# A change to a kernel

A Trainium2 kernel in Tile. Each change is traced through the code before it is run; then its result is given, and at the end why.

## The inputs

From the reference program:

~~~python
D_MODEL = 2048
BATCH = 1
SEQ = 256
DEPTH = 1
CHUNK = 64
EPS = 1e-6
MIX_WIDTH = D_MODEL
SSD_HEAD_DIM = 64
SSD_INNER = MIX_WIDTH // 2
SSD_HEADS = SSD_INNER // SSD_HEAD_DIM
SSD_GROUPS = 2
SSD_STATE = 128
SSD_CONV = 4
SSD_CONV_DIM = SSD_INNER + 2 * SSD_GROUPS * SSD_STATE
FOX_HEAD_DIM = 64
FOX_INNER = MIX_WIDTH - SSD_INNER
FOX_HEADS = FOX_INNER // FOX_HEAD_DIM
Q_BLOCK = 128
PEER_HEADS = 8
PEER_N_KEYS = 128
PEER_N_EXPERTS = PEER_N_KEYS * PEER_N_KEYS
PEER_KEY_DIM = 256
PEER_TOPK = 16
PEER_TOKEN_BLOCK = 128
IN_SPLITS = (SSD_INNER, SSD_CONV_DIM, SSD_HEADS, FOX_INNER, FOX_INNER, FOX_INNER, FOX_HEADS)
IN_PROJ_DIM = sum(IN_SPLITS)
N_MEM = 256
HEAD_DIM = 128
N_ATTN_HEADS = 8
ATTN_WIDTH = N_ATTN_HEADS * HEAD_DIM
CONV_CH = D_MODEL // 2
MIX_WIDTH_2 = ATTN_WIDTH + CONV_CH
IN_WIDTH = 3 * ATTN_WIDTH + 2 * CONV_CH
CONV_K = 31
MOBA_BLOCK = 256
MOBA_TOPK = 3
Q_CHUNK = 64
N_BUCKETS = 32
MAX_DISTANCE = 2048
N_CROSS_HEADS = 4
CROSS_HEAD_DIM = 128
def setup_inputs(seed=0):
    out = dict(first_inputs(seed))
    for name, value in second_inputs(seed + 1).items():
        if name != "x":
            out[name + "_2"] = value
    return out
def setup_inputs(seed=0):
    import zlib
    import numpy as np
    out = dict(_drawn_inputs(seed))
    spreads = {}
    factors = {'g_mix_2': 5.426,
     'conv_b_2': 3.152,
     'conv_ln_g_2': 5.822,
     'conv_ln_b_2': 6.466,
     'g_cross_2': 8.0,
     'g_mem_2': 8.0,
     'g_mlp_2': 9.465,
     'g_final_2': 7.911}
    for name, (base, spread) in spreads.items():
        noise = np.random.default_rng([zlib.crc32(name.encode()), seed]).standard_normal(out[name].shape)
        drawn = base * np.exp(spread * noise) if base else spread * noise
        out[name] = __import__('jax').numpy.asarray(drawn.astype(out[name].dtype))
    for name, factor in factors.items():
        out[name] = (out[name] * factor).astype(out[name].dtype)
    return out
~~~

## The kernel

This version passes the check below. Parts that the changes do not touch are left out, as marked.

~~~python
import math
from collections import deque
from contextlib import ExitStack
import numpy as np
import concourse.bass as bass
from concourse import mybir
F32 = mybir.dt.float32
F32R = mybir.dt.float32r
F16 = mybir.dt.float16
U32 = mybir.dt.uint32
AF = mybir.ActivationFunctionType
OP = mybir.AluOpType
AX = mybir.AxisListType
PSUM = bass.MemoryType.PSUM
DRAM = bass.MemoryType.DRAM
P = 128
T = 256
D = 2048
KD = D // P
EPS = 1e-6
NEG = -1e30
GSCALE = 2.0 ** 15
VEC = {}
# ... lines 24 to 31 left out
NVEC = _o
CON = {}
# ... lines 34 to 40 left out
NCON = _o
def build(tc, A, out):
# ... lines 43 to 45 left out
    with es:
        const = es.enter_context(tc.tile_pool(name="const", bufs=1))
        main = es.enter_context(tc.tile_pool(name="main", bufs=1))
        wp = es.enter_context(tc.tile_pool(name="wstream", bufs=3))
        ps = es.enter_context(tc.tile_pool(name="psum", bufs=2, space=PSUM))
        dram = es.enter_context(tc.tile_pool(name="dram", bufs=1, space=DRAM))
        lanes = [deque(), deque()]
        turn = [0]
        def later(gen, lane=0):
            lanes[lane].append(gen)
        def step(n=1):
            while n and (lanes[0] or lanes[1]):
                turn[0] ^= 1
                lane = lanes[turn[0]]
                if lane:
                    if next(lane[0], lanes) is lanes:
                        lane.popleft()
                    else:
                        n -= 1
        def drain():
            step(-1)
        def load_w(src, kt=4, n=512):
            raw = wp.tile([P, 4, 512], F32, name="raw", bufs=3)
            nc.sync.dma_start(raw[:, :kt, :n], src)
            return raw
        share, count = [0], [0]
        def split_w(raw, k0, kt=2, n=512):
            hi = wp.tile([P, 2, 512], F32R, name="whi", bufs=3)
            lo = wp.tile([P, 2, 512], F32R, name="wlo", bufs=3)
            nc.scalar.copy(hi[:, :kt, :n], raw[:, k0 : k0 + kt, :n])
            count[0] += 1
            eng = nc.gpsimd if share[0] and count[0] % share[0] == 0 else nc.vector
            eng.tensor_sub(
                lo[:, :kt, :n], raw[:, k0 : k0 + kt, :n], hi[:, :kt, :n].bitcast(F32)
            )
            return hi, lo
        def gemm_block(xh, xl, ks, src, evac, rate=2):
            acc = [ps.tile([P, 512], F32, name="acc%d" % t) for t in range(2)]
            n = len(ks)
            for g in range(0, n, 4):
                raw = load_w(src(g // 4))
                for k0 in range(0, 4, 2):
                    hi, lo = split_w(raw, k0)
                    for k in range(2):
                        kk = ks[g + k0 + k]
                        first = g + k0 + k == 0
                        last = g + k0 + k == n - 1
                        for t in range(2):
                            tsl = slice(t * P, t * P + P)
                            mm(acc[t], xh[:, kk, tsl], hi[:, k], start=first, stop=False)
                            mm(acc[t], xh[:, kk, tsl], lo[:, k], start=False, stop=False)
                            mm(acc[t], xl[:, kk, tsl], hi[:, k], start=False, stop=last)
                step(rate)
            evac(acc)
        def new_hT():
            h = main.tile([P, KD, T], F32R, name="hTh", tag="hTh", bufs=2)
            l = main.tile([P, KD, T], F32R, name="hTl", tag="hTl", bufs=2)
            return h, l
        def scratch(shape, tag):
            return main.tile(shape, F32, name="scr", tag=tag, bufs=2)
        def tp_tile():
            return ps.tile([P, 512], F32, name="tp")
        def mm_tile():
            return ps.tile([P, 512], F32, name="mm")
        def tpose(src, ncols=2):
            tp = tp_tile().rearrange("p (c t) -> p c t", c=2)
            for c in range(ncols):
                for t in range(2):
                    nc.tensor.transpose(tp[:, c, t * P : t * P + P], src(c, t), ident)
            return tp
        def split_x(h, l, c0, tp, n=2, g=None):
            if g is None:
                nc.scalar.copy(h[:, c0 : c0 + n], tp[:, :n])
                nc.vector.tensor_sub(l[:, c0 : c0 + n], tp[:, :n], h[:, c0 : c0 + n].bitcast(F32))
                return
            for c in range(n):
                s = g[:, c0 + c : c0 + c + 1]
                nc.scalar.activation(h[:, c0 + c], tp[:, c], AF.Copy, scale=s)
                nc.vector.scalar_tensor_tensor(
                    l[:, c0 + c], tp[:, c], s, h[:, c0 + c].bitcast(F32), OP.mult, OP.subtract
                )
        def transpose_block(h, l, x, nb, g, gc0=0):
            for c2 in range(0, 4, 2):
                c = nb * 4 + c2
                tp = tpose(lambda j, t: x[:, t, (c + j) * P : (c + j + 1) * P])
                split_x(h, l, c, tp, g=g)
        def rstd_of(ss, n, name, extra=None):
            tot = main.tile([P, 2], F32, name="rtot", bufs=2)
            nc.vector.tensor_reduce(tot, ss, AX.X, OP.add)
            if extra is not None:
                nc.vector.tensor_mul(tot, tot, extra)
            nc.scalar.activation(tot, tot, AF.Sqrt, bias=epsc, scale=1.0 / n)
            r = main.tile([P, 2], F32, name=name, bufs=1)
            nc.vector.reciprocal(r, tot)
            return r
        def sq_sum(x, acc_col, n=512):
            junk = main.tile([P, 512], F16, name="junk", bufs=1)
            nc.scalar.activation(junk[:, :n], x, AF.Square, accum_out=acc_col)
        con = const.tile([P, NCON], F32)
        vec = const.tile([P, NVEC], F32)
        nc.sync.dma_start(vec, A["vecs"])
        C = {n: con[:, a:b] for n, (a, b) in CON.items()}
        V = {n: vec[:, a:b] for n, (a, b) in VEC.items()}
        ident = C["ident"]
        epsc = const.tile([P, 1], F32)
# ... lines 151 to 155 left out
def phase_pool(tc, name, right=False):
    kw = {"side": "right" if tc.default_side == "left" else "left"} if right else {}
    return tc.tile_pool(name=name, bufs=1, reuse_waits="tile", **kw)
class NS:
    def __init__(self, d):
        self.__dict__.update(d)
def bc(ap, shape):
    return ap.to_broadcast(shape)
def front(env):
    z = NS(env)
    nc, ps, main, wp, A, tc, mm = z.nc, z.ps, z.main, z.wp, z.A, z.tc, z.mm
    V, C, ident = z.V, z.C, z.ident
    es2 = ExitStack()
    fp = es2.enter_context(phase_pool(tc, "fox", True))
    with phase_pool(tc, "ssd", True) as sp:
        xh, xl = z.new_hT()
        xT = z.scratch([P, KD, T], "hTh")
        def load_x(g):
            gs = slice(4 * g, 4 * g + 4)
            nc.sync.dma_start(xT[:, gs], A["xT"][:, gs])
            for k in range(4 * g, 4 * g + 4):
                s = V["ln1"][:, k : k + 1]
                nc.scalar.activation(xh[:, k], xT[:, k], AF.Copy, scale=s)
                nc.vector.scalar_tensor_tensor(
                    xl[:, k], xT[:, k], s, xh[:, k].bitcast(F32), OP.mult, OP.subtract
                )
        def src(nb):
            return lambda g: A["w_in"][nb, g]
        def src0(g):
            load_x(g)
            return A["w_in"][0, g]
        pre0 = []
        def evac0(acc):
            nc.sync.dma_start(z.con, A["cons"])
            for t in range(2):
                xr = z.load_w(A["x"][:, t].rearrange("p (a b) -> p a b", b=512))
                for b in range(4):
                    z.sq_sum(xr[:, b], ss[:, t, b : b + 1])
            pre0.extend(acc)
        ss = main.tile([P, 2, 4], F32, name="ss", bufs=2)
        z.gemm_block(xh, xl, range(16), src0, evac0)
        r = z.rstd_of(ss, D, "rstd1")
        r8 = main.tile([P, 2], F32, name="rstd1q")
# ... lines 199 to 201 left out
        cat = fp.tile([P, 2, 32], F32)
        dt = sp.tile([P, 2, 16], F32)
        acc = z.mm_tile()
        for k0 in range(0, 16, 8):
            wh = wp.tile([P, 2, 512], F32R, name="whi", bufs=3)
            wl = wp.tile([P, 2, 512], F32R, name="wlo", bufs=3)
            wd = wdt[:, 0, k0 * 32 : k0 * 32 + 256].rearrange("p (k n) -> p k n", n=32)
            v = lambda a, j: a.rearrange("p a (k j n) -> p (a k) j n", j=4, n=32)[:, :, j]
            for j in range(4):
                nc.scalar.copy(v(wh, j), wd)
# ... lines 212 to 218 left out
        dT = sp.tile([32, T], F32)
# ... lines 220 to 227 left out
        cum = fp.tile([P, 2, 32], F32)
        acT = sp.tile([16, T], F32)
        cfT = fp.tile([16, T], F32)
        ea = sp.tile([P, 16], F32)
        def decays():
            cat2 = cat.rearrange("p a b -> p (a b)")
            e = sp.tile([P, 64], F32)
            s = sp.tile([P, 64], F32)
            s2 = sp.tile([P, 64], F32)
            pl = sp.tile([P, 64], F32)
# ... lines 238 to 254 left out
            Ae = sp.tile([P, 16], F32)
# ... lines 256 to 261 left out
            for t in range(2):
                o = t * 32
                mm(pc[:, o : o + 16], C["tri"], cat[:, t, :16], start=True, stop=True)
                mm(pc[:, o + 16 : o + 32], C["tri"], cat[:, t, 16:32], start=True, stop=t == 0)
                if t:
                    mm(pc[:, o + 16 : o + 32], C["ones"], cat[:, 0, 16:32], start=False, stop=True)
            nc.vector.tensor_copy(cum.rearrange("p a b -> p (a b)"), pc[:, :64])
            pc = z.mm_tile()
            for t in range(2):
                mm(pc[:16, t * P : t * P + P], cat[:, t, :16], C["tri"], start=True, stop=True)
                o = T + t * P
                mm(pc[:16, o : o + P], cat[:, t, 16:32], C["tri"], start=True, stop=t == 0)
                if t:
                    mm(pc[:16, o : o + P], cat[:, 0, 16:32], C["ones"], start=False, stop=True)
            nc.vector.tensor_copy(acT, pc[:16, :T])
            nc.vector.tensor_scalar_mul(cfT, pc[:16, T:], -1.0)
            nc.scalar.activation(ea, cum[:, 1, :16], AF.Exp)
            yield
        cv = sp.tile([P, 12, T], F32)
        def conv(nb, sb):
            for c2 in range(0, 4, 2):
                tp = z.tpose(lambda j, t: sb[:, t, (c2 + j) * P : (c2 + j + 1) * P])
                for j in range(2):
                    ch = nb * 4 + c2 + j
# ... lines 286 to 298 left out
        def evac_xbc(nb):
            def f(acc):
                sb = fp.tile([P, 2, 512], F32, name="pre", bufs=2)
                for t in range(2):
                    nc.scalar.activation(sb[:, t], acc[t], AF.Copy, scale=r[:, t : t + 1])
                z.later(conv(nb, sb))
            return f
        evac_xbc(0)(pre0)
        z.later(decays())
        for nb in range(1, 3):
            z.gemm_block(xh, xl, range(16), src(nb), evac_xbc(nb))
        sz = sp.tile([P, 2, 1024], F32)
        def evac_z(nb):
            def f(acc):
                for t in range(2):
                    nc.scalar.activation(
                        sz[:, t, nb * 512 : nb * 512 + 512], acc[t], AF.Silu, scale=r[:, t : t + 1]
                    )
            return f
        for nb in range(2):
            z.gemm_block(xh, xl, range(16), src(3 + nb), evac_z(nb))
        def ssd():
            xs = sp.tile([P, 2, 1024], F32)
            xdt = sp.tile([P, 2, 1024], F32)
# ... lines 323 to 335 left out
            Bt = sp.tile([P, 2, P], F32)
# ... lines 337 to 340 left out
            cb = sp.tile([P, 2, 2, P], F32)
            pc = z.mm_tile()
            for g in range(2):
                for t in range(2):
                    tsl = slice(t * P, t * P + P)
                    o = (g * 2 + t) * P
                    mm(pc[:, o : o + P], cv[:, 8 + g, tsl], cv[:, 10 + g, tsl], start=True, stop=True)
            nc.vector.tensor_copy(cb.rearrange("p a b c -> p (a b c)"), pc)
            ssg = sp.tile([P, 2, 2], F32)
            yield
            for g in range(2):
                gs = slice(g * 512, g * 512 + 512)
                py = [z.mm_tile() for t in range(2)]
                st = sp.tile([P, 512], F32, name="st", bufs=1)
                for hq in range(2):
                    L = sp.tile([P, 4, 2, P], F32, name="L", bufs=2)
                    h0 = g * 8 + hq * 4
                    for hh in range(0, 4, 2):
                        pr = z.tp_tile()
                        for j in range(2):
                            h = h0 + hh + j
                            mm(pr[:, j * T : j * T + T], ident[:16, h : h + 1].to_broadcast([16, P]), acT, start=True, stop=True)
                        for j in range(2):
                            h = h0 + hh + j
# ... lines 365 to 373 left out
                    xd = sp.tile([P, 4, 64], F32, name="xd", bufs=2)
# ... lines 375 to 379 left out
                    pst = z.tp_tile()
                    mm(pst[:, :T], Bt[:, g], xd.rearrange("p h d -> p (h d)"), start=True, stop=True)
                    nc.scalar.copy(st[:, hq * T : hq * T + T], pst[:, :T])
                    yield
# ... lines 384 to 391 left out
                    for t in range(2):
                        for hh in range(4):
                            c = (hq * 4 + hh) * 64
                            mm(py[t][:, c : c + 64], L[:, hh, t], xdt[:, t, g * 512 + c : g * 512 + c + 64], start=True, stop=True)
                po = z.tp_tile()
                mm(po, cv[:, 10 + g, P:], st, start=True, stop=True)
                for t in range(2):
                    yy = xs[:, t, gs]
# ... lines 400 to 405 left out
                    if t:
                        yo = sp.tile([P, 8, 64], F32, name="yo")
# ... lines 408 to 416 left out
            rg = sp.tile([P, 2, 2], F32)
# ... lines 418 to 423 left out
            for c in range(0, 8, 2):
                tp = z.tpose(lambda j, t: xs[:, t, (c + j) * P : (c + j + 1) * P])
                z.split_x(mh, ml, c, tp, g=V["ssd_norm"])
                yield
        z.later(ssd())
        def tposed(pool, sb, name):
            o = pool.tile([P, 4, T], F32, name=name)
            for c2 in range(0, 4, 2):
                tp = z.tpose(lambda j, t: sb[:, t, (c2 + j) * P : (c2 + j + 1) * P])
                nc.scalar.copy(o[:, c2 : c2 + 2], tp)
            return o
        def qkv(half, pool):
            sb = {}
            def evac(n):
                def f(acc):
                    if n == "v":
                        sb[n] = pool.tile([P, 2, 512], F32, name="v_f")
                    else:
                        sb[n] = fp.tile([P, 2, 512], F32, name="pre", bufs=2)
                    rr = r8 if n == "q" else r
                    for t in range(2):
                        nc.scalar.activation(sb[n][:, t], acc[t], AF.Copy, scale=rr[:, t : t + 1])
                    if n != "v":
                        sb[n] = tposed(pool, sb[n], n + "T")
                return f
            for i, n in enumerate("qkv"):
                z.gemm_block(xh, xl, range(16), src(5 + 3 * half + i), evac(n))
            return half, sb["q"], sb["k"], sb["v"]
        def heads(half, qT, kT, v):
            for pr in range(4):
                for j in range(2):
# ... lines 455 to 457 left out
                    for t in range(2):
                        o, n = t * P, (t + 1) * P
                        mm(sc[:, o : o + n], qT[hp, pr, t * P : t * P + P], kT[hp, pr, :n], start=True, stop=False)
                        mm(sc[:, o : o + n], ident[:16, h : h + 1].to_broadcast([16, P]), cfT[:, :n], start=False, stop=True)
                    s = softmax_causal(
                        z, fp, sc,
                        lambda t: (cum[:, t, 16 + h : 17 + h], OP.add, C["mask_qk"][:, P * (1 - t) :]),
                    )
                    yield
# ... lines 467 to 473 left out
    xp = z.es.enter_context(tc.tile_pool(name="xp", bufs=1))
    x = xp.tile([P, 2, D], F32, name="x")
    nc.sync.dma_start(x, A["x"])
    env["x"] = x
    z.later(heads(*args))
    f2 = es2.enter_context(phase_pool(tc, "fox2", True))
    args = qkv(1, f2)
    z.drain()
    z.later(heads(*args))
    def res(nb, ss=None):
        sl = slice(nb * 512, nb * 512 + 512)
        def f(acc):
            for t in range(2):
                nc.vector.tensor_add(x[:, t, sl], acc[t], x[:, t, sl])
                if ss is not None:
                    z.sq_sum(x[:, t, sl], ss[:, t, nb : nb + 1])
        return f
    env["res"] = res
    for nb in range(4):
        z.gemm_block(mh, ml, range(8), lambda g: A["w_out"][nb, g], res(nb))
    z.drain()
    ss2 = main.tile([P, 2, 4], F32, name="ss", bufs=2)
    th, tl = z.new_hT()
    for nb in range(4):
        z.gemm_block(mh, ml, range(8, 16), lambda g: A["w_out"][nb, 2 + g], res(nb, ss2))
        z.transpose_block(th, tl, x, nb, V["ln2"])
    env["th"], env["tl"] = th, tl
    env["r2"] = z.rstd_of(ss2, D, "rstd2")
    es2.close()
def softmax_causal(z, pool, sc, bias):
    nc = z.nc
    s = pool.tile([P, 384], F32, name="s_att", bufs=3)
    mx = pool.tile([P, 2], F32, name="mx_att", bufs=2)
    sm = pool.tile([P, 2], F32, name="sm_att", bufs=2)
    for t in range(2):
        sl = slice(t * P, t * P + (t + 1) * P)
        scal, op, b = bias(t)
        nc.vector.scalar_tensor_tensor(s[:, sl], sc[:, sl], scal, b, op, OP.add)
        nc.vector.tensor_reduce(mx[:, t : t + 1], s[:, sl], AX.X, OP.max, negate=True)
        nc.scalar.activation(s[:, sl], s[:, sl], AF.Exp, bias=mx[:, t : t + 1], accum_out=sm[:, t : t + 1])
    nc.vector.reciprocal(sm, sm)
    for t in range(2):
        sl = slice(t * P, t * P + (t + 1) * P)
        nc.vector.tensor_scalar_mul(s[:, sl], s[:, sl], sm[:, t : t + 1])
    return s
def attend(z, pool, s, v, vs):
    nc = z.nc
    tp = z.tp_tile()
    for j in range(3):
        nc.tensor.transpose(tp[:, j * P : j * P + P], s[:, j * P : j * P + P], z.ident)
    pt = pool.tile([P, 384], F32, name="pt_att", bufs=2)
    nc.scalar.copy(pt, tp[:, :384])
    po = z.mm_tile()
    z.mm(po[:, :T], v[:, 0, vs], pt[:, :T], start=True, stop=False)
    z.mm(po[:, P:T], v[:, 1, vs], pt[:, T:384], start=False, stop=True)
    return po
def peer(env):
    z = NS(env)
    nc, ps, main, wp, A, tc, mm = z.nc, z.ps, z.main, z.wp, z.A, z.tc, z.mm
    V, C, ident, x, r2 = z.V, z.C, z.ident, z.x, z.r2
    th, tl = z.th, z.tl
    TB = 8
    NC = 32
    es2 = ExitStack()
    rp = es2.enter_context(phase_pool(tc, "route", True))
    with phase_pool(tc, "peer") as pp:
        gsel = pp.tile([P, 2, P], F32)
        i1s = pp.tile([P, 2, P], F32)
        i2s = pp.tile([P, 2, P], F32)
        sall = z.scratch([P, 2, 16, P], "hTh")
        scr = z.scratch([P, 4, 4 * T], "hTl")
        k12s = scr[:, 2].rearrange("p (a b c) -> p a b c", a=2, b=4)
        def scores(nb):
            def f(acc):
                k12 = k12s[:, nb % 2]
                nc.sync.dma_start(k12, A["k12"][:, nb * 4 : nb * 4 + 4])
                sb = scr[:, 0].rearrange("p (t c) -> p t c", t=2)
                for t in range(2):
                    nc.scalar.activation(sb[:, t], acc[t], AF.Copy, scale=r2[:, t : t + 1])
                qT = scr[:, 1].rearrange("p (c t) -> p c t", c=4)
                for c2 in range(0, 4, 2):
                    tp = z.tpose(lambda j, t: sb[:, t, (c2 + j) * P : (c2 + j + 1) * P])
                    nc.scalar.copy(qT[:, c2 : c2 + 2], tp)
                for t in range(2):
                    pc = z.mm_tile()
                    for j in range(4):
                        mm(pc[:, j * P : j * P + P], qT[:, j, t * P : t * P + P], k12[:, j], start=True, stop=True)
                    nc.scalar.copy(sall[:, t, nb * 4 : nb * 4 + 4].rearrange("p a b -> p (a b)"), pc)
            return f
        def top16(src, vals, idx):
            n = src.shape[-1]
            tmp = scr[:, 3, 0:T]
            nc.vector.max(vals[:, 0:8], src)
            nc.vector.max_index(idx[:, 0:8], vals[:, 0:8], src)
            nc.vector.match_replace(tmp[:, :n], vals[:, 0:8], src, -3e38)
            nc.vector.max(vals[:, 8:16], tmp[:, :n])
            nc.vector.max_index(idx[:, 8:16], vals[:, 8:16], tmp[:, :n])
        def route(h, t):
            v = rp.tile([P, 2, 16], F32, name="v_p", bufs=2)
            iu = rp.tile([P, 2, 16], U32, name="iu_p", bufs=2)
            for j in range(2):
                top16(sall[:, t, 2 * h + j], v[:, j], iu[:, j])
                yield
            fi = rp.tile([P, 2, 16], F32, name="if_p", bufs=2)
            nc.vector.tensor_copy(fi, iu)
            cd = scr[:, 3, T : 2 * T].rearrange("p (a b) -> p a b", b=16)
            nc.vector.tensor_add(
                cd,
                v[:, 0].unsqueeze(2).to_broadcast([P, 16, 16]),
                v[:, 1].unsqueeze(1).to_broadcast([P, 16, 16]),
            )
            sc = rp.tile([P, 16], F32, name="sc_p", bufs=2)
            pu = rp.tile([P, 16], U32, name="pu_p", bufs=2)
            yield
            top16(cd.rearrange("p a b -> p (a b)"), sc, pu)
            yield
            ab = rp.tile([P, 2, 16], U32, name="ab_p", bufs=2)
            nc.vector.tensor_scalar(ab[:, 0], pu, 4, None, OP.logical_shift_right)
            nc.vector.tensor_scalar(ab[:, 1], pu, 15, None, OP.bitwise_and)
            abf = rp.tile([P, 2, 16], F32, name="abf_p", bufs=2)
            nc.vector.tensor_copy(abf, ab)
            for w, dst in ((0, i1s), (1, i2s)):
                eq = scr[:, 3, 2 * T : 3 * T].rearrange("p (a b) -> p a b", b=16)
                nc.vector.tensor_tensor(
                    eq,
                    abf[:, w].unsqueeze(2).to_broadcast([P, 16, 16]),
                    C["iota"][:, :16].unsqueeze(1).to_broadcast([P, 16, 16]),
                    OP.is_equal,
                )
                nc.vector.tensor_mul(eq, eq, fi[:, w].unsqueeze(1).to_broadcast([P, 16, 16]))
                nc.vector.tensor_reduce(dst[:, t, h * 16 : h * 16 + 16], eq, AX.X, OP.add)
                yield
            mx = rp.tile([P, 1], F32, name="mx_p", bufs=2)
            sm = rp.tile([P, 1], F32, name="sm_p", bufs=2)
            nc.vector.tensor_scalar_mul(mx, sc[:, 0:1], -1.0)
            nc.scalar.activation(sc, sc, AF.Exp, bias=mx, accum_out=sm)
            nc.vector.reciprocal(sm, sm)
            nc.vector.tensor_scalar_mul(gsel[:, t, h * 16 : h * 16 + 16], sc, sm)
        i1T = pp.tile([P, T], F16)
        i2T = pp.tile([P, T], F16)
        gh = pp.tile([P, T], F16)
        gl = pp.tile([P, T], F16)
        iota = pp.tile([P, P, TB], F16)
        nc.vector.tensor_copy(iota, C["iota"].unsqueeze(2).to_broadcast([P, P, TB]))
        def selected():
            gT = scr[:, 3, 3 * T :]
            gr = scr[:, 3, 2 * T : 3 * T]
            tp = z.tp_tile()
            for t in range(2):
                nc.tensor.transpose(tp[:, t * P : t * P + P], i1s[:, t], ident)
                nc.tensor.transpose(tp[:, T + t * P : T + t * P + P], i2s[:, t], ident)
            nc.vector.tensor_copy(i1T, tp[:, :T])
            nc.vector.tensor_copy(i2T, tp[:, T:])
            tp = z.tp_tile()
            for t in range(2):
                nc.tensor.transpose(tp[:, t * P : t * P + P], gsel[:, t], ident)
            nc.vector.tensor_scalar_mul(gT, tp[:, :T], GSCALE)
            nc.vector.tensor_copy(gh, gT)
            nc.vector.tensor_sub(gr, gT, gh)
            nc.vector.tensor_copy(gl, gr)
        def gates(q, Ga, Gb, t0, first):
            pg = z.mm_tile().rearrange("p (t i) -> p t i", i=NC)
            for s0 in range(0, 16, TB):
                tsl = slice(t0 + s0, t0 + s0 + TB)
                B = pp.tile([P, P, TB], F16, name="ohB", bufs=2)
                nc.vector.tensor_tensor(B, iota, i2T[:, tsl].unsqueeze(1).to_broadcast([P, P, TB]), OP.is_equal)
                Ao = pp.tile([P, NC, TB], F16, name="ohA", bufs=2)
                Ah = pp.tile([P, NC, TB], F16, name="ohAh", bufs=2)
                Al = pp.tile([P, NC, TB], F16, name="ohAl", bufs=2)
                sh = [P, NC, TB]
                nc.vector.tensor_tensor(
                    Ao, iota[:, q * NC : q * NC + NC], i1T[:, tsl].unsqueeze(1).to_broadcast(sh), OP.is_equal
                )
                nc.vector.tensor_mul(Ah, Ao, gh[:, tsl].unsqueeze(1).to_broadcast(sh))
                nc.vector.tensor_mul(Al, Ao, gl[:, tsl].unsqueeze(1).to_broadcast(sh))
                for t in range(TB):
                    mm(pg[:, s0 + t], B[:, :, t], Ah[:, :, t], start=True, stop=False)
                    mm(pg[:, s0 + t], B[:, :, t], Al[:, :, t], start=False, stop=True)
            for G, i0 in ((Ga, 0), (Gb, 16)):
                Gv = G[:, :, t0 : t0 + 16].rearrange("p i t -> p t i")
                src = pg[:, :, i0 : i0 + 16]
                if first and not i0:
                    nc.vector.scalar_tensor_tensor(Gv, src, 1.0 / GSCALE, Gv, OP.mult, OP.mult)
                else:
                    nc.scalar.activation(Gv, src, AF.Copy, scale=1.0 / GSCALE)
        def up(e, evac, rate=1):
            for nb in range(4):
                def f(acc):
                    ge = [pp.tile([P, 512], F32, name="ge_p", bufs=3) for t in range(2)]
                    for t in range(2):
                        nc.scalar.activation(ge[t], acc[t], AF.Gelu, scale=r2[:, t : t + 1])
                    for c2 in range(0, 4, 2):
                        tp = z.tpose(lambda j, t: ge[t][:, (c2 + j) * P : (c2 + j + 1) * P])
                        evac(nb * 4 + c2, tp)
                z.gemm_block(th, tl, range(16), lambda g: A["peer_u"][e * 4 + nb, g], f, rate)
        def down(e, wh, wl, fin=None):
            for nb in range(4):
                z.gemm_block(wh, wl, range(16), lambda g: A["peer_v"][e, nb, g], (fin or env["res"])(nb), 1)
        slots = [pp.tile([P, 16, T], F32, name="G%d" % i) for i in range(3)]
        def all_gates(q, first):
            for t0 in range(0, T, 16):
                gates(q, slots[2 * q % 3], slots[(2 * q + 1) % 3], t0, first)
                yield
        def routing(nb):
            for h in range(2 * nb, 2 * nb + 2):
                for t in range(2):
                    yield from route(h, t)
            if nb == 3:
                selected()
                yield
                yield from all_gates(0, True)
        z.share[0] = 4
        for nb in range(4):
            z.gemm_block(th, tl, range(16), lambda g: A["wq"][nb, g], scores(nb), 3)
            z.later(routing(nb))
        for e in range(2):
            def evac0(c, tp):
                nc.scalar.copy(slots[2 * e][:, c : c + 2], tp)
            up(e, evac0, 3)
        z.drain()
        z.share[0] = 0
        es2.close()
        for e in range(2):
            wh, wl = z.new_hT()
            for c in range(0, 16, 2):
                src = slots[e][:, c : c + 2]
                nc.scalar.copy(wh[:, c : c + 2], src)
                nc.vector.tensor_sub(wl[:, c : c + 2], src, wh[:, c : c + 2].bitcast(F32))
            if e == 0:
                for c in range(0, 16, 4):
                    src = slots[1][:, c : c + 4]
                    nc.vector.tensor_mul(src, src, slots[2][:, c : c + 4])
                z.later(all_gates(1, False))
            down(e, wh, wl)
        for e in range(2, 8):
            if e % 2 == 0:
                z.drain()
            wh, wl = z.new_hT()
            def evac1(c, tp):
                g = slots[e % 3][:, c : c + 2]
                nc.vector.tensor_mul(g, tp, g)
                nc.scalar.copy(wh[:, c : c + 2], g)
                nc.vector.tensor_sub(wl[:, c : c + 2], g, wh[:, c : c + 2].bitcast(F32))
            up(e, evac1)
            if e % 2 == 0 and e < 6:
                z.later(all_gates(e // 2 + 1, False))
            if e < 7:
                down(e, wh, wl)
        lnf = pp.tile([P, D], F32, name="lnf", tag="G0")
        nc.sync.dma_start(lnf, A["lnf"].partition_broadcast(P))
        sa = main.tile([P, 2, 4], F32, name="ss", bufs=2)
        sb = main.tile([P, 2, 4], F32, name="ssb", bufs=1)
        nh, nl = z.new_hT()
        def fin(nb):
            def f(acc):
                sl = slice(nb * 512, nb * 512 + 512)
                for t in range(2):
                    xx = x[:, t, sl]
                    nc.vector.tensor_add(xx, acc[t], xx)
                    z.sq_sum(xx, sa[:, t, nb : nb + 1])
                    nc.vector.tensor_mul(xx, xx, lnf[:, sl])
                    z.sq_sum(xx, sb[:, t, nb : nb + 1])
                z.transpose_block(nh, nl, x, nb, V["g_mix"])
            return f
        down(7, wh, wl, fin)
        r0 = z.rstd_of(sa, D, "rstd3")
        r0s = main.tile([P, 2], F32, name="rstd3s")
        nc.vector.tensor_mul(r0s, r0, r0)
        r1 = z.rstd_of(sb, D, "rstd4", extra=r0s)
        nc.vector.tensor_mul(r1, r1, r0)
        for t in range(2):
            nc.vector.tensor_scalar_mul(x[:, t], x[:, t], r0[:, t : t + 1])
        env["nh"], env["nl"] = nh, nl
        env["rn"] = r1
def second(env):
    z = NS(env)
    nc, ps, main, wp, A, tc, mm = z.nc, z.ps, z.main, z.wp, z.A, z.tc, z.mm
    V, C, ident, x = z.V, z.C, z.ident, z.x
    res = env["res"]
    nh, nl, r = z.nh, z.nl, z.rn
    with phase_pool(tc, "mix2") as fp:
        mh, ml = z.new_hT()
        def src(nb):
            return lambda g: A["w_in2"][nb, g]
        rb = fp.tile([33, 8], F32)
        nc.vector.memset(rb[32:33], NEG)
        nc.sync.dma_start(rb[0:32], A["rel_bias"])
        scr = fp.tile([P, 2, 512], F32, name="scr", tag="uv", bufs=2)
        bk, bv = scr[:33, 0, :384], scr[:, 1, :384]
        nc.sync.dma_start(bk, A["bucket"])
        bias = fp.tile([P, 8, T], F32)
        bd = z.dram.tile([8, P, 384], F32)
        for h in range(8):
            pb = z.mm_tile()
            mm(pb[:, :384], rb[:, h : h + 1].to_broadcast([33, P]), bk, start=True, stop=True)
            nc.scalar.copy(bv, pb[:, :384])
            nc.sync.dma_start(bd[h], bv)
            nc.sync.dma_start(bias[:, h], toeplitz(bd[h]))
        hc = fp.tile([P, 8, T + 30], F32)
        nc.vector.memset(hc[:, :, :30], 0.0)
        cc = fp.tile([P, 8, T], F32)
        def conv(half):
            for c in range(half * 4, half * 4 + 4):
                w = V["conv_w2"][:, c * 31 : c * 31 + 31]
                o = cc[:, c]
                nc.vector.tensor_scalar(o, hc[:, c, 0:T], w[:, 0:1], V["conv_b2"][:, c : c + 1], OP.mult, OP.add)
                for tap in range(1, 31):
                    nc.vector.scalar_tensor_tensor(
                        o, hc[:, c, tap : tap + T], w[:, tap : tap + 1], o, OP.mult, OP.add
                    )
                    if tap % 3 == 0:
                        yield
        for half in range(2):
            uv = fp.tile([P, 2, 512], F32, name="uv", bufs=2)
            ug = fp.tile([P, 2, 512], F32, name="ug", bufs=1)
            def ev(acc):
                for t in range(2):
                    nc.scalar.activation(uv[:, t], acc[t], AF.Copy, scale=r[:, t : t + 1])
            def eg(acc):
                for t in range(2):
                    nc.scalar.activation(ug[:, t], acc[t], AF.Sigmoid, scale=r[:, t : t + 1])
                    nc.vector.tensor_mul(uv[:, t], uv[:, t], ug[:, t])
                for c2 in range(0, 4, 2):
                    tp = z.tpose(lambda j, t: uv[:, t, (c2 + j) * P : (c2 + j + 1) * P])
                    c = half * 4 + c2
                    nc.scalar.copy(hc[:, c : c + 2, 30:], tp)
            z.gemm_block(nh, nl, range(16), src(half * 2), ev)
            z.gemm_block(nh, nl, range(16), src(half * 2 + 1), eg)
            z.later(conv(half))
            z.share[0] = 4
        def tposed(sb, name):
            o = fp.tile([P, 4, T], F32, name=name, bufs=2)
            for c2 in range(0, 4, 2):
                tp = z.tpose(lambda j, t: sb[:, t, (c2 + j) * P : (c2 + j + 1) * P])
                nc.scalar.copy(o[:, c2 : c2 + 2], tp)
            return o
        def qkv(half):
            sb = {}
            def evac(n):
                def f(acc):
                    sb[n] = fp.tile([P, 2, 512], F32, name="v_m" if n == "v" else "uv", bufs=2)
                    for t in range(2):
                        nc.scalar.activation(sb[n][:, t], acc[t], AF.Copy, scale=r[:, t : t + 1])
                    if n != "v":
                        sb[n] = tposed(sb[n], n + "T")
                return f
            for i, n in enumerate("qkv"):
                z.gemm_block(nh, nl, range(16), src(4 + 3 * half + i), evac(n))
            return half, sb["q"], sb["k"], sb["v"]
        sc8 = 128 ** -0.5
        def heads(half, qT, kT, v):
            for j in range(4):
                h = half * 4 + j
                sc = z.mm_tile()
                for t in range(2):
                    o, n = t * P, (t + 1) * P
                    mm(sc[:, o : o + n], qT[:, j, t * P : t * P + P], kT[:, j, :n], start=True, stop=True)
                s = softmax_causal(z, fp, sc, lambda t: (sc8, OP.mult, bias[:, h, P * (1 - t) :]))
                yield
                po = attend(z, fp, s, v, slice(j * P, j * P + P))
                nc.scalar.copy(mh[:, h], po[:, :T])
                nc.vector.tensor_sub(ml[:, h], po[:, :T], mh[:, h].bitcast(F32))
                yield
        args = qkv(0)
        z.later(heads(*args), 1)
        args = qkv(1)
        z.later(heads(*args), 1)
        z.drain()
        z.share[0] = 0
        onesc = C["ones"]
        pm = z.mm_tile()
        for c in range(8):
            mm(pm[:, :T], onesc, cc[:, c], start=c == 0, stop=c == 7)
        mu = fp.tile([P, T], F32)
        nc.vector.tensor_scalar_mul(mu, pm[:, :T], 1.0 / 1024)
        pv = z.mm_tile()
        for c in range(0, 8, 2):
            for j in range(2):
                nc.vector.tensor_sub(cc[:, c + j], cc[:, c + j], mu)
            sq = fp.tile([P, 2, T], F32, name="sq", tag="uv", bufs=2)
            nc.scalar.activation(sq, cc[:, c : c + 2], AF.Square)
            for j in range(2):
                mm(pv[:, :T], onesc, sq[:, j], start=c + j == 0, stop=c + j == 7)
        rv = fp.tile([P, T], F32)
        nc.scalar.activation(rv, pv[:, :T], AF.Sqrt, bias=z.epsc, scale=1.0 / 1024)
        nc.vector.reciprocal(rv, rv)
        for c in range(8):
            nc.vector.tensor_mul(cc[:, c], cc[:, c], rv)
            nc.scalar.activation(
                cc[:, c], cc[:, c], AF.Silu, bias=V["ln_b2"][:, c : c + 1], scale=V["ln_g2"][:, c : c + 1]
            )
            nc.scalar.copy(mh[:, 8 + c], cc[:, c])
            nc.vector.tensor_sub(ml[:, 8 + c], cc[:, c], mh[:, 8 + c].bitcast(F32))
        for nb in range(4):
            z.gemm_block(mh, ml, range(8), lambda g: A["w_out2"][nb, g], res(nb))
        ss = main.tile([P, 2, 4], F32, name="ss", bufs=2)
        qh, ql = z.new_hT()
        for nb in range(4):
            z.gemm_block(mh, ml, range(8, 16), lambda g: A["w_out2"][nb, 2 + g], res(nb, ss))
            z.transpose_block(qh, ql, x, nb, V["g_cross"])
        r = z.rstd_of(ss, D, "rstd5")
    with phase_pool(tc, "cross") as fp:
        meh, mel = z.new_hT()
        ssm = main.tile([P, 2, 4], F32, name="ssb", bufs=1)
        def memory():
            for g in range(4):
                mT = fp.tile([P, 4, T], F32, name="mT", bufs=2)
                nc.sync.dma_start(mT, A["memT"][:, 4 * g : 4 * g + 4])
                for c in range(4):
                    k = 4 * g + c
                    s = V["g_mem"][:, k : k + 1]
                    nc.scalar.activation(meh[:, k], mT[:, c], AF.Copy, scale=s)
                    nc.vector.scalar_tensor_tensor(
                        mel[:, k], mT[:, c], s, meh[:, k].bitcast(F32), OP.mult, OP.subtract
                    )
                    if c % 2:
                        yield
            for t in range(2):
                mn = fp.tile([P, D], F32, name="mn", bufs=2)
                nc.sync.dma_start(mn, A["mem"][:, t])
                for b in range(4):
                    z.sq_sum(mn[:, b * 512 : b * 512 + 512], ssm[:, t, b : b + 1])
                    yield
        z.later(memory())
        out_t = {}
        def ev(n, rr):
            def f(acc):
                sb = fp.tile([P, 2, 512], F32, name="c_" + n)
                for t in range(2):
                    nc.scalar.activation(sb[:, t], acc[t], AF.Copy, scale=rr[:, t : t + 1])
                if n == "v":
                    out_t[n] = sb
                    return
                o = fp.tile([P, 4, T], F32, name="c_T" + n)
                for c2 in range(0, 4, 2):
                    tp = z.tpose(lambda j, t: sb[:, t, (c2 + j) * P : (c2 + j + 1) * P])
                    nc.scalar.copy(o[:, c2 : c2 + 2], tp)
                out_t[n] = o
            return f
        z.gemm_block(qh, ql, range(16), lambda g: A["w_c"][0, g], ev("q", r))
        z.drain()
        rm = z.rstd_of(ssm, D, "rstdm")
        z.gemm_block(meh, mel, range(16), lambda g: A["w_c"][1, g], ev("k", rm))
        qT, kT = out_t["q"], out_t["k"]
        oh = fp.tile([P, 4, T], F32R)
        ol = fp.tile([P, 4, T], F32R)
        sc8 = 128 ** -0.5
        pts = {}
        def weights(h):
            sc = z.mm_tile()
            for t in range(2):
                mm(sc[:, t * T : t * T + T], qT[:, h, t * P : t * P + P], kT[:, h], start=True, stop=True)
            yield
            mx = fp.tile([P, 2], F32, name="mx_c", bufs=2)
            sm = fp.tile([P, 2], F32, name="sm_c", bufs=2)
            s = fp.tile([P, 2, T], F32, name="s_c", bufs=2)
# ... lines 930 to 945 left out
            pt = fp.tile([P, 2, T], F32, name="pt_c", bufs=4)
# ... lines 947 to 949 left out
        for h in range(4):
            z.later(weights(h), h % 2)
        z.gemm_block(meh, mel, range(16), lambda g: A["w_c"][2, g], ev("v", rm), 3)
        z.drain()
        v = out_t["v"]
# ... lines 955 to 961 left out
        ss = main.tile([P, 2, 4], F32, name="ss", bufs=2)
        fh, fl = z.new_hT()
        for nb in range(4):
            z.gemm_block(oh, ol, range(4), lambda g: A["wo_c"][nb, g], res(nb, ss))
            z.transpose_block(fh, fl, x, nb, V["g_mlp"])
        r = z.rstd_of(ss, D, "rstd6")
    with phase_pool(tc, "mlp") as fp:
        gf = fp.tile([P, D], F32)
        nc.sync.dma_start(gf, A["g_final"].partition_broadcast(P))
        ss = main.tile([P, 2, 4], F32, name="ss", bufs=2)
        for q in range(4):
            hh, hl = z.new_hT()
            for nb in range(4):
                def f(acc):
                    sb = fp.tile([P, 2, 512], F32, name="hid", bufs=2)
                    for t in range(2):
                        nc.scalar.activation(sb[:, t], acc[t], AF.Relu, scale=r[:, t : t + 1])
                    nc.scalar.activation(sb, sb, AF.Square)
                    for c2 in range(0, 4, 2):
                        tp = z.tpose(lambda j, t: sb[:, t, (c2 + j) * P : (c2 + j + 1) * P])
                        z.split_x(hh, hl, nb * 4 + c2, tp)
                z.gemm_block(fh, fl, range(16), lambda g: A["w1"][q * 4 + nb, g], f)
            for nb in range(4):
                z.gemm_block(hh, hl, range(16), lambda g: A["w2"][nb, q * 4 + g], res(nb, ss if q == 3 else None))
        r = z.rstd_of(ss, D, "rstd7")
        for nb in range(4):
# ... lines 988 to 991 left out
def toeplitz(rows):
    return bass.AP(rows.tensor, rows.offset + 127, [[383, P], [1, T]])
def tiles(w):
    K, N = w.shape
    return np.ascontiguousarray(w.reshape(K // 512, 4, P, N // 512, 512).transpose(3, 0, 2, 1, 4))
def feat(v):
    v = np.asarray(v)
    n = v.shape[0] // P
    return v.reshape((n, P) + v.shape[1:]).transpose((1, 0) + tuple(range(2, v.ndim + 1))).reshape(P, -1)
# ... lines 1001 to 1018 left out
def layout(I):
    A = {}
# ... lines 1021 to 1030 left out
    A["w_out"] = tiles(I["w_out"])
    A["wq"] = tiles(I["peer_wq"])
    k12 = np.stack([I["peer_k1"], I["peer_k2"]], 1).reshape(16, P, P)
    A["k12"] = np.ascontiguousarray(k12.transpose(2, 0, 1))
# ... lines 1035 to 1058 left out
    A["g_final"] = I["g_final_2"].reshape(D)
    rows = lambda *v: np.broadcast_to(np.concatenate(v), (P, sum(len(a) for a in v)))
    vec = {
        "ln1": feat(I["ln1_w"]), "ln2": feat(I["ln2_w"]), "lnf": feat(I["lnf_w"]),
# ... lines 1063 to 1074 left out
def kernel(**inputs):
    import concourse.bacc as _bacc
    import concourse.tile as _tile
    from concourse.bass_utils import run_bass_kernel_spmd as _run
    nc = _bacc.Bacc("TRN2", target_bir_lowering=False, num_devices=1)
    arrays, A = {}, {}
    for name, a in layout({n: np.asarray(a) for n, a in inputs.items()}).items():
        a = np.ascontiguousarray(a)
        arrays[f"in_{name}_dram"] = a
        A[name] = nc.dram_tensor(f"in_{name}_dram", a.shape, mybir.dt.from_np(a.dtype), kind="ExternalInput").ap()
    out = nc.dram_tensor("out_0_dram", (1, T, D), F32, kind="ExternalOutput").ap()
# ... lines 1086 to 1090 left out
~~~

## The check

Each version is built for the chip and then run in the instruction-level simulator with its race detector on. The run must end, and the outputs must be finite and agree with the reference within bounds. A version can fail by a data race, a semaphore race, a deadlock, NaN or inf, wrong values, a read of memory that it has not written, or a refusal by the build. The simulator fills memory that was never written with NaN and refuses most reads of bytes that still belong to an earlier tile. Tile gives a tile its slot at its first write; tiles of one tag take their slots in the order in which the code first writes them, while other ready work may be reordered; a deadlock over slots is found when the kernel is built.

## Change 1, to the kernel above

~~~diff
--- before.py
+++ after.py
@@ -684,12 +684,12 @@
                 yield from all_gates(0, True)
         z.share[0] = 4
         for nb in range(4):
-            z.gemm_block(th, tl, range(16), lambda g: A["wq"][nb, g], scores(nb), 3)
+            z.gemm_block(th, tl, range(16), lambda g: A["wq"][nb, g], scores(nb), 4)
             z.later(routing(nb))
         for e in range(2):
             def evac0(c, tp):
                 nc.scalar.copy(slots[2 * e][:, c : c + 2], tp)
-            up(e, evac0, 3)
+            up(e, evac0, 1 if e else 4)
         z.drain()
         z.share[0] = 0
         es2.close()
~~~

### Trace

1. The diff has two hunks of rates.
   - In the `scores` loop, the last argument of `z.gemm_block` goes from 3 to 4. It touches only how many yields `step(rate)` takes per weight group.
   - `up(e, evac0, 3)` becomes `up(e, evac0, 1 if e else 4)`: rate 4 for e=0, rate 1 for e=1. It touches when the lane generators run relative to the writes of `slots[0]` and `slots[2]`. No shape, tag, bank or index changes.

2. The step budget comes first. `for g in range(0, n, 4):` with n=16 gives 4 groups, and each ends with `step(rate)`, ahead of `evac(acc)`. One block therefore takes 4·rate yields. In `step`, an exhausted generator is popped without `n -= 1`, so every count is a real yield. Lane 1 is empty here, since `z.later(routing(nb))` uses lane 0 and `front` drained its work before peer.

3. Yields in `route`: 2 in the `top16` loop, 1 after `pu`, 1 after the second `top16`, and 2 in the `w` loop, which makes 6. `routing(nb)` makes 2·2=4 routes, so 24 yields. The four routings give 96. For nb==3, `selected()` yields once as number 97, and `all_gates(0, True)` yields 16 times as numbers 98 to 113. The call producing number 98 runs `gates` at t0=0.

4. Does the first hunk starve or overrun a score read? During nb=0 the lane is empty. During nb=1, 16 yields run, of 24 queued; by the end of nb=2, 32 of 48; by the end of nb=3, 48 of 72. `routing(k)` is queued only after `scores(k)` has written columns `4k` to `4k+3` of `sall`, and route reads `2*h+j` with h in 2k, 2k+1, the same columns. Each read follows its write in the code, so the score reads are sound. The old rate gave 36 at this point.

5. Does the second hunk keep the gates behind `up(0)`? The multiplied gate is
   `nc.vector.scalar_tensor_tensor(Gv, src, 1.0 / GSCALE, Gv, OP.mult, OP.mult)` with `Gv = G[:, :, t0 : t0 + 16]`. For q=0, `Ga` is `slots[0]`, so it reads all 16 chunks of `slots[0]`. The values that it multiplies are written to those chunks only by `nc.scalar.copy(slots[2 * e][:, c : c + 2], tp)` at e=0, from the evacuation `f` of block nb, at `nb * 4 + c2`.

6. The `up(0)` blocks at rate 4, by hand:
   - nb=0: yields 49 to 64, then chunks 0 to 3 are written.
   - nb=1: yields 65 to 80, then chunks 4 to 7.
   - nb=2: yields 81 to 96, then chunks 8 to 11.
   - nb=3: group 0 runs yields 97 to 100, so `selected()` and then gates for t0=0, 16 and 32. Groups 1 to 3 run 101 to 112, t0=48 up to t0=224. Only then does `evac(acc)` write chunks 12 to 15.
   
   At the old rate the count was 36+48=84 at the end of `up(0)`, so no gate had begun.

7. Could another write have filled chunks 12 to 15 before yield 98? The third slot is a separate tile, and `Gb` is `slots[1]`. Nothing else printed writes `slots[0]` earlier. The tile has its slot by then, through the nb=0 evacuation, yet its tail has no writer in the code before the read. Dependencies follow the traced order, so nothing makes that read wait for the later copy; the later copy instead waits for the read. The bytes `[12:16, 0:16]` are therefore read before their tile writes them.

8. What do those bytes hold? Either nothing was ever written there, or an earlier phase tile of `front` lay there, since its right-side pools are closed and their space is reusable. Both are reads of bytes the tile has not written. Had the run gone on, the copy of block 3 would overwrite the gated product with ungated values for t0 0 to 239, a second fault met later.

9. Remaining places. `up(1)` at rate 1 could take 16 yields, but only number 113 remains, with t0=240; it runs after all of `slots[0]` is written. `z.drain()` then finds nothing left to yield. `z.share[0] = 4` only picks the engine of the low part and is unchanged. No slot cycle is seen: the gate tiles rotate as before.

10. Weighing: the early read at yield 98 is fixed by code order, so it holds on every schedule and is met first; the lost gating comes after it. The forecast is a refused read of unwritten or foreign bytes in `slots[0]`, with NaN as the nearest alternative form.

Verdict before the run: it reads memory that it has not written, or goes out of bounds (chance of passing: 3 in 100).

### Result

The version read memory that it had not written, or went out of bounds.

~~~text
RuntimeError: Attempt to read data for sbuf tensor G0_3380 (id: 470) accessed memory that's potentially conflicting with
  - xdt_1113 (line 322, 
~~~

## Trying a fix

Steps 6 and 7 found it: gates read `slots[0]`, the message's G0_3380, before chunks 12 to 15 are written; xdt_1113 is the earlier tile there, and the message is cut. Queuing the gates after `up(0)` supplies the order and keeps all new rates.

~~~diff
--- before.py
+++ after.py
@@ -682,5 +682,4 @@
                 selected()
                 yield
-                yield from all_gates(0, True)
         z.share[0] = 4
         for nb in range(4):
@@ -691,4 +690,6 @@
                 nc.scalar.copy(slots[2 * e][:, c : c + 2], tp)
             up(e, evac0, 1 if e else 4)
+            if e == 0:
+                z.later(all_gates(0, True))
         z.drain()
         z.share[0] = 0
~~~

The 97 routing yields end in the last block of `up(0)`, after which the lane is empty. The 16 gate yields then start with every chunk of `slots[0]` written, and `up(1)` at rate 1 takes all 16. `selected()` still precedes them. The new risk is the denser routing before the third slot's first write, or a slot cycle; separate tags and unchanged tile counts make both small. Chance of passing: 93 in 100.

The patched version passed the check.

The run confirms that queuing the gates after `up(0)` removes the refused read with all three new rates kept; the patched version was not run on a chip. It cures the fault, since the order now comes from the place of `z.later(all_gates(0, True))` and not from a yield count. It gives up only the start of gates inside the last block of `up(0)`, which was the fault. No other printed place needs the same mend.

## Why change 1 failed

Dependencies follow the traced order, and a generator's code is traced when `step` resumes it, not when `z.later` queues it. The gated product must therefore be resumed only after the last `evac0` of `up(0)`. Nothing in the lane states that order: before the change only the count kept it, 36+48=84 yields against a first gate at 98.

A chip would be harmed too (not run): by code order, `evac0` later overwrites chunks 12 to 15 with ungated values for tokens 0 to 239.

The trace in hindsight. The real cause was reached before the run: step 6 decided it by placing yields 97 to 112 ahead of the last `evac(acc)`, and step 7 found no earlier writer. Both hold when recounted, with 15 gates early.

Step 8 left open whether the bytes were never written or had belonged to a tile of `front`; the message points to the latter. The second fault, lost gating on chunks 12 to 15, cannot occur in the patched version, since its gates are queued after `up(0)`. Steps 1, 4 and 5 speak of two hunks, but the printed diff is one hunk with two changed calls; the slip did not affect the count.

To carry over. When a change alters how many steps an interleaved generator takes per block, count its yields against the blocks that write what it reads, and check that each reading step still comes after the writes of the bytes it reads; here every gate step reads all 16 chunks of `slots[0]`, so even the first must follow the last write, and only the old rates kept that order.
